# A change to a kernel

A Trainium2 kernel in raw Bass. Each change is traced through the code before it is run; then its result is given, and at the end why.

## The inputs

From the reference program:

~~~python
D_MODEL = 1024
BATCH = 1
SEQ = 1024
DEPTH = 4
DEC_BATCH = 1
DEC_SEQ = 32
PAST_LEN = 512
CHUNK = 64
N_MIXERS = 3
Q_BLOCK = 128
EPS = 1e-6
NEG = -1e30
MIX_W = D_MODEL
MEM_TOKENS = 256
MEM_HEADS = 4
MEM_HEAD_DIM = 64
MEM_W = MEM_HEADS * MEM_HEAD_DIM
BRANCH_W = MIX_W - MEM_W
GATE_W = MIX_W
A_HEADS = 12
A_HEAD_DIM = 64
A_BAND_CHUNKS = 8
A_PAST_ROWS = A_BAND_CHUNKS * CHUNK
A_REL_CLIP = 128
B_HEADS = 6
B_HEAD_DIM = 64
B_V_DIM = 2 * B_HEAD_DIM
C_HEADS = 12
C_NOPE = 64
C_ROPE = 32
C_V = 64
C_Q_LORA = 384
C_KV_LORA = 256
ROPE_BASE = 10000.0
N_A = (DEPTH + 2) // 3
N_B = (DEPTH + 1) // 3
N_C = DEPTH // 3
IN_A = 3 * A_HEADS * A_HEAD_DIM + MEM_W + GATE_W
IN_B = 2 * B_HEADS * 2 * B_HEAD_DIM + B_HEADS * B_V_DIM + MEM_W + GATE_W
IN_C = C_Q_LORA + C_KV_LORA + C_ROPE + MEM_W + GATE_W
kernel_name = "hybrid_chunk_stream_encoder_step"
~~~

The reference program's inputs, by name, type and shape:

~~~text
x_prompt: float32 [1, 1024, 1024]
x_sample: float32 [1, 32, 1024]
cache_a_k: float32 [2, 1, 512, 12, 64]
cache_a_v: float32 [2, 1, 512, 12, 64]
cache_b_k: float32 [1, 1, 512, 6, 2, 64]
cache_b_v: float32 [1, 1, 512, 6, 128]
cache_c_lat: float32 [1, 1, 512, 256]
cache_c_rope: float32 [1, 1, 512, 32]
cache_mem_k: float32 [4, 1, 256, 4, 64]
cache_mem_v: float32 [4, 1, 256, 4, 64]
mem_prompt: float32 [1, 256, 1024]
norm_g: float32 [4, 1024]
final_g: float32 [1024]
mem_norm_g: float32 [4, 1024]
w_mem_kv: float32 [4, 1024, 512]
w_out: float32 [4, 1024, 1024]
w_in_a: float32 [2, 1024, 3584]
rel_bias_a: float32 [2, 257, 12]
w_in_b: float32 [1, 1024, 3584]
lambda_b: float32 [1, 4, 64]
subln_g_b: float32 [1, 128]
w_in_c: float32 [1, 1024, 1952]
q_norm_g_c: float32 [1, 384]
kv_norm_g_c: float32 [1, 256]
w_uq_c: float32 [1, 384, 1152]
w_ukv_c: float32 [1, 256, 1536]
~~~

## The kernel

This version passes the check below. Parts that the changes do not touch are left out, as marked.

~~~python
import math
from contextlib import ExitStack
import numpy as np
import concourse.bass as bass
from concourse import mybir
F32 = mybir.dt.float32
F32R = mybir.dt.float32r
ALU = mybir.AluOpType
ACT = mybir.ActivationFunctionType
D = 1024
KT = D // 128
SEQ, DEC, PAST = 1024, 32, 512
TOK = SEQ + DEC
KEYS = TOK + PAST
MEMT = 256
CHUNK_TOK = TOK // 3
CHUNK_KEY = KEYS // 4
DEPTH, CHUNK = 4, 64
BAND = 640
EPS = 1e-6
NEG = -1e30
Q_LORA, KV_LORA, ROPE = 384, 256, 32
SCALE_64 = 64.0 ** -0.5
SCALE_C = 96.0 ** -0.5
KINDS = "ABCA"
LAM_INIT = 0.8 - 0.6 * math.exp(-0.3 * 1)
PASSES = ((0, 0), (0, 1), (1, 0))
PV_PASSES = ((0, 0), (1, 0), (0, 1))
G_NORM, G_FINAL, G_MEM, G_SUB, G_Q, G_KV = 0, 32, 40, 72, 73, 76
N_GAINS = 78
PROB = 4928
class Tile:
    def __init__(self, q0, rows, segs, bias0):
        self.q0, self.rows, self.segs, self.bias0 = q0, rows, segs, bias0
        self.width = segs[-1][1] + segs[-1][2]
class Chunk:
    def __init__(self, cells, rects, mults):
        self.cells, self.rects, self.mults = cells, rects, mults
class Unit:
    def __init__(self, job, g, tiles, chunks, q0, qn):
        self.job, self.g, self.tiles, self.chunks = job, g, tiles, chunks
        self.q0, self.qn = q0, qn
        self.size = 2 * sum(t.width for t in tiles)
        self.decoded = g == 4
class Job:
    def __init__(self, n, kind, layer, index, tile):
        self.n, self.kind, self.layer, self.index, self.tile = n, kind, layer, index, tile
        self.v_turned, self.sides = [], {}
        self.units = units_of(self)
class Side:
    def __init__(self, n, weight, k_tiles, what, a, cols, dst, job, chunk, chunks, bank):
        self.n, self.weight, self.k_tiles, self.what = n, weight, k_tiles, what
        self.a, self.cols, self.dst, self.job = a, cols, dst, job
        self.chunk, self.chunks, self.bank = chunk, chunks, bank
        self.before = None
def key_segments(first, count):
    return [(first + a, a, min(512, count - a)) for a in range(0, count, 512)]
def token_chunks(total, size):
    return [(a, min(size, total - a)) for a in range(0, total, size)]
def prompt_tiles(kind, g):
    tiles, spans = [], []
# ... lines 62 to 76 left out
    chunks = []
    if kind == "B":
        listed = [(b, (0, 1)) for b in both] + [(b, (t,)) for t in range(2) for b in alone[t]]
# ... lines 80 to 110 left out
    kind = job.kind
# ... lines 112 to 126 left out
    tiles = [Tile(SEQ, DEC, segs, 384 if kind == "B" else 0)]
    return Unit(job, 4, tiles, [Chunk(cells, rects, mults)], SEQ, DEC)
def units_of(job):
    out = []
    for g in (0, 1, 2, 3) if job.kind == "M" else (1, 2, 0, 3):
        tiles, spans = prompt_tiles(job.kind, g)
        out.append(Unit(job, g, tiles, prompt_chunks(job.kind, spans), 256 * g, 256))
    return out + [decoded_unit(job)]
V_TURNS = {"M": [(0, [0, 128, 256, 384], 128)]}
V_TURNS["A"] = V_TURNS["B"] = [(0, [0, 128, 256, 384], 128), (4, [512, 640, 768, 896], 128), (12, [SEQ], DEC)]
V_TURNS["C"] = V_TURNS["A"] + [(8, [TOK, TOK + 128, TOK + 256, TOK + 384], 128)]
THIRDS, QUARTERS, KEY_QUARTERS = (token_chunks(TOK, CHUNK_TOK), token_chunks(TOK, TOK // 4),
                                  token_chunks(KEYS, CHUNK_KEY))
OPERANDS = {
    "M": [("mq", KT, THIRDS)],
    "A": [("q", KT, THIRDS), ("k", KT, THIRDS), ("v", KT, THIRDS)],
    "C": [("uqe", 3, THIRDS), ("uqo", 3, QUARTERS), ("ck", 2, KEY_QUARTERS), ("cv", 2, KEY_QUARTERS)],
}
OPERANDS["B"] = OPERANDS["A"]
BESIDE = {"M": (0, 1, 1, 0, 0), "A": (2, 1, 3, 2, 1), "B": (2, 1, 3, 2, 1), "C": (3, 3, 5, 3, 1)}
AHEAD = {"M": 1, "A": 0, "B": 0, "C": 0}
OUT_ORDER = (6, 7, 0, 1, 2, 3, 4, 5)
OUT_EARLY = (6,)
class Plan:
    def __init__(self):
        self.order = []
        self.weights = []
        self.sides = []
# ... lines 155 to 164 left out
    def phase(self, name, **more):
        more["before"] = dict(turns=self.n_turns, scores=self.n_scores, unit=self.unit_done,
                              side=self.sides[-1] if self.sides else None)
        self.order.append(("phase", self.n_phases, name, more))
        self.n_phases += 1
    def weight(self, source, index, k_tiles, late=False):
        n = len(self.weights)
        self.weights.append((source, index, k_tiles, late))
        return n
    def used(self, *weights):
        for w in weights:
            if w + 2 < len(self.weights) and not self.weights[w + 2][3]:
                self.split(w + 2)
    def split(self, n):
        self.order.append(("wsplit", n))
        if n + 2 < len(self.weights) and not self.weights[n + 2][3]:
            self.order.append(("wload", n + 2))
    def job(self, kind, layer, index, tile):
        j = Job(len(self.jobs), kind, layer, index, tile)
        j.before = self.jobs[-1] if self.jobs else None
        j.stored_before = self.stored
        if kind in "AB":
# ... lines 187 to 201 left out
        return j
    def side(self, weight, k_tiles, what, a, cols, dst, job, chunk, chunks, bank):
        s = Side(len(self.sides), weight, k_tiles, what, a, cols, dst, job, chunk, chunks, bank)
        s.before, s.unit_before = self.bank_held[bank], self.unit_done
        self.bank_held[bank] = s
        self.sides.append(s)
        return s
    def operand_sides(self, job, bank_of):
        out = []
        for what, kt, chunks in OPERANDS[job.kind]:
            w = job.operand_weights[what]
            job.sides[what] = [self.side(w, kt, what, a, n, None, job, c, len(chunks), bank_of(len(out) + c))
                               for c, (a, n) in enumerate(chunks)]
            out += job.sides[what]
        return out
    def part(self, s, part, parts):
        self.order.append(("part", s, part, parts))
        if part == parts - 1 and s.chunk == s.chunks - 1 and s.what != "mem":
            if s.what in ("k", "v"):
                self.order.append((s.what + "store", s.job))
            self.last_side[s.weight] = s
            self.used(s.weight)
    def scores(self, u, t):
        tile = u.tiles[t]
        n = self.n_scores
        self.n_scores += 1
        banks = (0, 1) if tile.width > 512 else (t % 2,)
        found = [self.score_bank[b] for b in banks if self.score_bank[b] is not None]
        for b in banks:
            self.score_bank[b] = n
        tile.n, tile.after, tile.at = n, max(found) if found else None, 512 * banks[0]
        self.order.append(("S", u, t))
    def times_v(self, u, c):
        if c == 0:
            u.o_before = self.bank_held[0]
            self.bank_held[0] = u
        self.order.append(("pv", u, c))
    def turn(self, u, c):
        u.chunks[c].a, u.chunks[c].p = self.n_turns, self.n_pairs
        self.n_turns += 1
        self.n_pairs += 1
        self.order.append(("turn", u, c))
    def v_turn(self, job, v):
        job.v_turned.append(self.n_turns)
        self.n_turns += 1
        self.order.append(("vt", job, v))
    def memory(self, layer, t):
        self.part(self.side(None, KT, "mem", 0, MEMT, 4 * layer + t, None, t, 4, t % 2), 0, 1)
    def sum_of_squares(self, u):
        u.sum_turn = self.n_turns
        self.sum_turns[self.n_turns] = u
        self.n_turns += 1
        self.order.append(("bsum", u))
    def stream(self, jobs, late=()):
        order = self.order
# ... lines 257 to 268 left out
        if first.kind in "AB":
            order.append(("vconv", first))
        order += [("N", units[0], 0), ("N", units[0], 1)]
        listed = []
# ... lines 273 to 299 left out
        order = self.order
        job, n = u.job, len(u.chunks)
# ... lines 302 to 366 left out
def course():
# ... lines 368 to 370 left out
    for layer, kind in enumerate(KINDS):
        x = dict(kind=kind)
        tiles = [p.weight("w8", w8 + i, KT) for i in (0, 1, 2, 3, 4, 5, 6, 8, 7, 9)]
        x["gates"], x["mq"] = tiles[:7] + tiles[8:9], tiles[7:8] + tiles[9:]
        w8 += 10
        if kind == "C":
            x["latents"] = [p.weight("w8", w8 + i, KT) for i in range(6)]
            w8 += 6
            x["pairs"] = [dict(uqe=p.weight("wc_q", 2 * i, 3), uqo=p.weight("wc_q", 2 * i + 1, 3),
                               ck=p.weight("wc_kv", 2 * i, 2), cv=p.weight("wc_kv", 2 * i + 1, 2))
                          for i in range(6)]
        else:
            x["pairs"] = [{what: p.weight("w8", w8 + 3 * i + c, KT) for c, what in enumerate("qkv")}
                          for i in range(6)]
            w8 += 18
        x["out"] = [p.weight("w8", w8 + i, KT, late=kind == "C" and i < 2) for i in range(KT)]
        w8 += KT
        layers.append(x)
    p.phase("memload", layer=0)
    p.phase("xload")
    p.order += [("wload", 0), ("wload", 1)]
    p.phase("norm", what="mem")
    for t in range(4):
        p.order += [("mnorm", 0, 2 * t), ("mnorm", 0, 2 * t + 1), ("msplit", 0, t)]
    p.split(0)
    for t in range(4):
        p.order += [("xsquare", 2 * t), ("xsquare", 2 * t + 1)]
        if t == 1:
            p.memory(0, 0)
            p.memory(0, 1)
    p.phase("norm", what="h", layer=0)
    ph = p.n_phases - 1
    p.memory(0, 2)
    p.order.append(("hhi", ph, 0))
    p.memory(0, 3)
    p.split(1)
    p.phase("memstore", layer=0)
    p.order += [("hhi", ph, k) for k in range(1, KT)]
    for layer, x in enumerate(layers):
        kind = x["kind"]
        memory = [p.job("M", layer, j, 6 + j) for j in range(2)]
        mixers = [p.job(kind, layer, i, i) for i in range(6)]
# ... lines 413 to 478 left out
    def __init__(self, sem):
        self.sem, self.value, self.final, self.values = sem, 0, 0, {}
    def mark(self, *key, by=1):
        self.value += by
        self.values[key] = self.value
        return self.sem
    def upto(self, *key):
        return self.sem, self.values.get(key, 0) if not self.final else self.values[key]
    def all(self):
        return self.sem, self.final
class Counting:
    def __getattr__(self, name):
        return self
    def __call__(self, *args, **more):
        return self
def encoder(nc, x_in, mem_in, w8, wc_q, wc_kv, gains_in, lambda_in, rel_in, kcache, vcache, lat_cache,
# ... lines 495 to 498 left out
    def sbuf(name, free, dtype=F32, at=None):
        size = 4 * int(np.prod(free))
        where = place[0] if at is None else at
        if at is None:
            place[0] += -(-size // 32) * 32
        return nc.alloc_sbuf_tensor_at(name, [128, *free], dtype, offset=where)
# ... lines 505 to 508 left out
    w_raw = sbuf("w_raw", [2, KT * 128])
    w_hi = sbuf("w_hi", [2, KT * 128], F32R)
    w_lo = sbuf("w_lo", [2, KT * 128], F32R)
# ... lines 512 to 516 left out
    mw_raw = sbuf("mw_raw", [4, KT * 128], F32, at=qkv_at)
    mw_lo = sbuf("mw_lo", [4, KT * 128], F32R, at=qkv_at)
    mw_hi = sbuf("mw_hi", [4, KT * 128], F32R, at=qkv_at + 16 * KT * 128)
# ... lines 520 to 524 left out
    mem_x = sbuf("mem_x", [KT, MEMT], F32, at=place[0])
# ... lines 526 to 549 left out
    h_v = h_flat[:, :].rearrange("p (s k t) -> p s k t", s=2, k=KT)
# ... lines 551 to 561 left out
    def halves_of_v(kind, rows, block, n):
        if kind == "B":
            return [split_v(v_flat[0:rows, 128 * (13 * x + block):128 * (13 * x + block + n)]) for x in range(2)]
        return v_hi[0:rows, block:block + n, :, 0:64], v_lo[0:rows, block:block + n]
    pairs = lambda x: x.rearrange("p (a b) -> p a b", a=2)
# ... lines 567 to 570 left out
    s_ps = [ctx.enter_context(nc.psum_tensor(f"scores{i}", [128, 1024], F32)) for i in range(2)]
    t_ps = [ctx.enter_context(nc.psum_tensor(f"turned{i}", [128, 512], F32)) for i in range(2)]
    acc = [ctx.enter_context(nc.psum_tensor(f"acc{i}", [128, 512], F32)) for i in range(2)]
    pair_banks = [s_ps[i // 2][:, 512 * (i % 2):512 * (i % 2) + 512] for i in range(4)] + [t[:, :] for t in t_ps]
    signals = []
    def signal(name):
        signals.append(Signal(ctx.enter_context(nc.semaphore(name))))
        return signals[-1]
    consts_loaded = signal("consts_loaded")
    ones_set, lam_dots, lam_exps, lam_set = (signal(n) for n in ("ones_set", "lam_dots", "lam_exps", "lam_set"))
    mem_loaded, rstd_stored = signal("mem_loaded"), signal("rstd_stored")
    mw_loaded = [signal(f"mw_loaded{i}") for i in range(4)]
    mw_hi_made, mw_lo_made = signal("mw_hi_made"), signal("mw_lo_made")
    mem_normed, mem_hi_made, mem_lo_made = signal("mem_normed"), signal("mem_hi_made"), signal("mem_lo_made")
    w_loaded = [signal(f"w_loaded{i}") for i in range(2)]
    whi_made, wlo_made = signal("whi_made"), signal("wlo_made")
    side_ready, side_read, side_turned = signal("side_ready"), signal("side_read"), signal("side_turned")
    pair_ready, pair_read = signal("pair_ready"), signal("pair_read")
# ... lines 589 to 600 left out
    b_squared, b_summed, b_logged, b_rooted = (signal(n) for n in ("b_squared", "b_summed", "b_logged", "b_rooted"))
    b_normed = signal("b_normed")
    squared, summed, logged, rooted = signal("squared"), signal("summed"), signal("logged"), signal("rooted")
    x_squared, x_summed = [signal(f"x_squared{i}") for i in range(2)], signal("x_summed")
    out_sq_added = signal("out_sq_added")
    normed, normed_hi, normed_lo = signal("normed"), signal("normed_hi"), signal("normed_lo")
    normed_stored = [signal(f"normed_stored{i}") for i in range(2)]
    y_hi, y_lo = signal("y_hi"), signal("y_lo")
    x_reloaded = [signal(f"x_reloaded{f}") for f in range(KT)]
    out_ready, out_added, x_stored = signal("out_ready"), signal("out_added"), signal("x_stored")
    memkv_stored, rotated = signal("memkv_stored"), signal("rotated")
    latcache_loaded, rope_loaded, latcache_hi, latcache_lo = (
        signal(n) for n in ("latcache_loaded", "rope_loaded", "latcache_hi", "latcache_lo"))
    keys_roped = signal("keys_roped")
    plan = course()
    out_tile = {w: (m["layer"], f) for t in plan.order if t[0] == "phase" and t[2] == "out"
                for m in (t[3],) for f, w in enumerate(m["weights"])}
    pair_weights = {w: (t[3]["layer"], i) for t in plan.order if t[0] == "phase" and t[2] == "pair"
                    for i, w in enumerate(t[3]["weights"])}
    def norm_plan(what, layer):
        if what == "mem":
            return [mem_x[:, k, :] for k in range(KT)], D, [(0, MEMT)], []
        if what == "h":
            return [], D, THIRDS, [(y_sb[:, k, :], G_NORM + 8 * layer + k, h_v[:, 0, k, :], h_v[:, 1, k, :], None)
                                   for k in range(KT)]
        if what == "final":
            return [], D, THIRDS, [(y_sb[:, k, :], G_FINAL + k, None, None, y_out[k * 128:(k + 1) * 128, :])
                                   for k in range(KT)]
        if what == "cq":
            return [c_tmp[:, k, :] for k in range(3)], Q_LORA, THIRDS, [
                (c_tmp[:, k, :], G_Q + k, cq_v[:, 0, k, :], cq_v[:, 1, k, :], None) for k in range(3)]
        return [c_tmp[:, 3 + k, :] for k in range(2)], KV_LORA, THIRDS, [
            (c_tmp[:, 3 + k, :], G_KV + k, lat_v[:, 0, k, 0:TOK], lat_v[:, 1, k, 0:TOK],
             lat_out[k * 128:(k + 1) * 128, :]) for k in range(2)]
    def norm_slot(n):
        return raw[n % 2][:, 0:TOK], 2
    def key_parts(job, part):
        if job.kind == "M":
            return (slice(0, 256), slice(0, 2 * MEMT)) if part == 0 else (slice(256, TOK), None)
        return (slice(0, 512), slice(0, 512)) if part == 0 else (slice(512, TOK), slice(512, KEYS))
# ... lines 641 to 654 left out
    def moving(s):
        if s.what == "mem":
            return lambda x, k: (mem_hi, mem_lo)[x][:, k, :]
        src = cq_v if s.what in ("uqe", "uqo") else lat_v if s.what in ("ck", "cv") else h_v
        return lambda x, k: src[:, x, k, s.a:s.a + s.cols]
    def stationary(s):
        if s.what == "mem":
            return mw_hi[:, s.dst % 4, :], mw_lo[:, s.dst % 4, :]
        return w_hi[:, s.weight % 2, :], w_lo[:, s.weight % 2, :]
    def stat_at(u, t):
        return 4 * (u.n % 2) + 2 * t
    def sum_square(u, t):
        at = 32 + 2 * (u.n % 4) + t
        return stat[0:u.tiles[t].rows, at:at + 1]
    def last_turn(job):
        return job.v_turned[-1]
    def sync_program(sp):
        for dst, src in ((ident[:, :], ident_in), (gains[:, :], gains_in), (slopes[:, :], slope_in),
                         (lam[:, :], lambda_in.partition_broadcast(128))):
            sp.dma_start(dst, src).then_inc(consts_loaded.mark("consts", by=16), 16)
        norm_key = None
        for item in plan.order:
            name = item[0]
            if name == "wload":
                n = item[1]
                source, index, kt, late = plan.weights[n]
                if late:
                    sp.wait_ge(*operand_lo.upto(plan.last_job[KINDS.index("C")].n, 1))
                if n >= 2:
                    sp.wait_ge(*wlo_made.upto(n - 2))
                src = dict(w8=w8, wc_q=wc_q, wc_kv=wc_kv)[source][index]
                sp.dma_start(w_raw[:, n % 2, 0:128 * kt], src).then_inc(w_loaded[n % 2].mark(n, by=16), 16)
            elif name == "phase":
                _, ph, what, more = item
                if what == "norm":
                    norm_key = ph
                    if more["what"] == "mem":
                        sp.wait_ge(*rooted.upto(ph))
                        sp.dma_start(rstd_scr, mem_rstd[:, :]).then_inc(rstd_stored.mark("mem", by=16), 16)
                    for n, step in enumerate(norm_plan(more["what"], more.get("layer", 0))[3]):
                        if step[4] is not None:
# ... lines 696 to 698 left out
                elif what == "memload":
                    layer = more["layer"]
                    if layer:
                        sp.wait_ge(*pv_done.upto(more["before"]["unit"].chunks[-1].p))
                        sp.wait_ge(*rstd_stored.upto("mem"))
                        sp.dma_start(mem_rstd[:, :], rstd_scr).then_inc(mem_loaded.mark("rstd", layer, by=16), 16)
                    sp.dma_start(mem_x[:, :, :], mem_in).then_inc(mem_loaded.mark(layer, by=16), 16)
                    for t in range(4):
                        sp.dma_start(mw_raw[:, t, :], w8[4 * layer + t]).then_inc(mw_loaded[t].mark(layer, by=16), 16)
                elif what == "xload":
                    for f in range(KT):
                        sp.dma_start(y_sb[:, f, :], x_in[:, f, :]).then_inc(x_reloaded[f].mark("x", by=16), 16)
                elif what == "memstore":
                    layer = more["layer"]
                    sp.wait_ge(*side_read.upto(more["before"]["side"].n))
                    sp.dma_start(memkv_out[:, 4 * layer:4 * layer + 4, :], mem_kv[:, :, :]).then_inc(
                        memkv_stored.mark(layer, by=16), 16)
                elif what == "operands":
                    sp.wait_ge(*normed_lo.upto(norm_key, KT - 1))
                    sp.wait_ge(*memkv_stored.upto(more["layer"]))
                    wide = 1024 if more["kind"] == "C" else MEMT
                    sp.dma_start(bias[:, 0:wide], cmask_in[:, 0:wide]).then_inc(
                        bias_loaded.mark("mask", more["layer"], by=16), 16)
                elif what == "latents":
                    sp.wait_ge(*o_read.upto(more["before"]["unit"].n))
                    sp.dma_start(c_cache[:, :, :], lat_cache).then_inc(latcache_loaded.mark("lat", by=16), 16)
                    sp.dma_start(rope_sb[:, :], rope_in).then_inc(rope_loaded.mark("rope", by=16), 16)
                    sp.dma_start(raw[1][64:96, TOK:KEYS], rope_cache).then_inc(rope_loaded.mark("rope", by=16), 16)
                elif what == "key_rope":
                    sp.wait_ge(*rotated.upto("keys", 2))
                    sp.dma_start(rope_out, raw[1][64:96, 0:TOK]).then_inc(k_stored.mark("rope", by=16), 16)
                elif what == "out":
                    layer = more["layer"]
# ... lines 732 to 734 left out
                    for f in range(KT):
                        sp.wait_ge(*y_lo.upto(layer, f))
                        sp.dma_start(y_sb[:, f, :], src[:, f, :]).then_inc(x_reloaded[f].mark(layer, by=16), 16)
            elif name == "kload":
                job = item[1]
# ... lines 740 to 795 left out
    def scalar_program(act):
# ... lines 797 to 799 left out
        norm_before = None
# ... lines 801 to 828 left out
                dst = raw[1 if what == "k" else 0][:, cols]
            act.activation(dst, src[:, 0:s.cols], func, scale=scale).then_inc(side_read.mark(s.n), 1)
        def norm(ph, what, layer):
            tiles, width, chunks, steps = norm_plan(what, layer)
            n = sum(c for _, c in chunks)
            if norm_before is not None and tiles:
                act.wait_ge(*normed_lo.upto(*norm_before))
            if what == "mem":
                act.wait_ge(*mem_loaded.upto(0))
            for k, tile in enumerate(tiles):
                if k >= 2:
                    act.wait_ge(*summed.upto(ph, k - 2))
                if what == "lat" and k < 2:
                    act.wait_ge(*normed_lo.upto(*norm_before))
                act.activation(raw[k % 2][:, 0:n], tile, ACT.Square).then_inc(squared.mark(ph, k), 1)
            if tiles:
                act.wait_ge(*summed.upto(ph, len(tiles) - 1))
            elif what == "h" and layer == 0:
                act.wait_ge(*x_summed.upto(KT - 1))
            else:
# ... lines 849 to 855 left out
            for i, step in enumerate(steps):
                if what != "h" and step[2] is not None:
                    act.wait_ge(*normed.upto(ph, i))
                    act.activation(step[2], norm_slot(i)[0], ACT.Copy).then_inc(normed_hi.mark(ph, i), 1)
            return (ph, len(steps) - 1) if steps else norm_before
        for item in plan.order:
# ... lines 862 to 1024 left out
    def vector_program(dve):
# ... lines 1026 to 1033 left out
        dve.scalar_tensor_tensor(out=neg_lam, in0=small[:, 6:7], scalar=-LAM_INIT, in1=small[:, 5:6],
                                 op0=ALU.add, op1=ALU.subtract).then_inc(lam_set.mark(0), 1)
        dve.tensor_scalar(sub_gain, gains[:, G_SUB:G_SUB + 1], 1.0 - LAM_INIT, None, ALU.mult).then_inc(lam_set.mark(1), 1)
        dve.wait_ge(*lam_set.upto(1))
        norm_key = None
        last_gate = None
        def low_half_of_y(layer, k):
            dve.wait_ge(*y_hi.upto(layer, k))
            dve.tensor_tensor(h_v[:, 1, k, :], y_sb[:, k, :], h_v[:, 0, k, :].bitcast(F32),
                              ALU.subtract).then_inc(y_lo.mark(layer, k), 1)
        def rotate(key, x, dst, tmp):
            dve.tensor_tensor(tmp[64:96], x[96:128], rope_v[96:128], ALU.mult)
            dve.tensor_tensor(dst[64:96], x[64:96], rope_v[64:96], ALU.mult).then_inc(rotated.mark(*key, 1), 1)
            dve.wait_ge(*rotated.upto(*key, 1))
            dve.tensor_tensor(dst[64:96], dst[64:96], tmp[64:96], ALU.add).then_inc(rotated.mark(*key, 2), 1)
        for item in plan.order:
            name = item[0]
            if name == "phase":
                _, ph, what, more = item
                if what == "norm":
                    norm_key = ph
                    kind = more["what"]
                    _, _, _, steps = norm_plan(kind, more.get("layer", 0))
                    if steps:
                        dve.wait_ge(*rooted.upto(ph))
                    else:
                        mem_key = ph
                    for n, (tile, g, hi, _, store) in enumerate(steps):
                        w = tile.shape[-1]
                        slot, slots = norm_slot(n)
                        if n >= slots and hi is not None:
                            dve.wait_ge(*normed_lo.upto(ph, n - slots))
                        if n >= 2 and store is not None:
                            dve.wait_ge(*normed_stored[n % 2].upto(ph, n - 2))
                        dve.scalar_tensor_tensor(out=slot, in0=tile, scalar=gains[:, g:g + 1], in1=rstd[:, 0:w],
                                                 op0=ALU.mult, op1=ALU.mult).then_inc(normed.mark(ph, n), 1)
                elif what == "latent_cache":
                    dve.wait_ge(*side_read.upto(more["before"]["side"].n))
                    dve.wait_ge(*latcache_loaded.upto("lat"))
                    dve.wait_ge(*rope_loaded.upto("rope"))
                    dve.tensor_copy(lat_v[:, 0, :, TOK:KEYS], c_cache[:, :, :]).then_inc(latcache_hi.mark(0), 1)
                elif what == "key_rope":
                    dve.wait_ge(*normed_stored[0].upto(norm_key, 0))
                    dve.wait_ge(*normed_stored[1].upto(norm_key, 1))
                    dve.wait_ge(*normed_lo.upto(norm_key, 1))
                    rotate(("keys",), pairs(c_tmp[:, 5, :]), pairs(raw[1][:, 0:TOK]), pairs(raw[0][:, 0:TOK]))
                    dve.wait_ge(*rotated.upto("keys", 2))
                    for i, keys in enumerate((k_sp, ko_v)):
                        for row in (64, 96):
                            dve.tensor_copy(keys[row:row + 32, 0, :], raw[1][64:96, :]).then_inc(keys_roped.mark("hi", i), 1)
                    for i, keys in enumerate((k_sp, ko_v)):
                        dve.wait_ge(*keys_roped.upto("hi", i))
                        dve.tensor_tensor(keys[64:96, 1, :], raw[1][64:96, :], keys[64:96, 0, :].bitcast(F32),
                                          ALU.subtract).then_inc(keys_roped.mark("first lo", i), 1)
                    for i, keys in enumerate((k_sp, ko_v)):
                        dve.wait_ge(*keys_roped.upto("first lo", i))
                        dve.tensor_copy(keys[96:128, 1, :], keys[64:96, 1, :].bitcast(F32)).then_inc(keys_roped.mark("lo"), 1)
                    dve.wait_ge(*k_stored.upto("rope"))
                elif what == "out":
# ... lines 1093 to 1112 left out
                        dst = qo_raw[:, s.a // half, s.a % half:s.a % half + s.cols]
                    if s.chunk == 0:
                        dve.wait_ge(*operand_lo.upto(s.job.before.n, 1))
                    dve.wait_ge(*side_ready.upto(s.n))
                    dve.scalar_tensor_tensor(out=dst, in0=acc[s.bank][:, 0:s.cols], scalar=SCALE_C, in1=rope_sb[:, cols],
                                             op0=ALU.mult, op1=ALU.mult).then_inc(side_turned.mark(s.n), 1)
            elif name == "xsquare" and item[1] % 2 == 1:
                f = item[1]
                dve.wait_ge(*x_reloaded[f].upto("x"))
                if f == 1:
                    dve.wait_ge(*rooted.upto(mem_key))
                else:
                    dve.wait_ge(*x_summed.upto(f - 2))
# ... lines 1126 to 1128 left out
            elif name == "mnorm":
                _, layer, k = item
                g = G_MEM + 8 * layer + k
                dve.wait_ge(*rooted.upto(mem_key))
                dve.wait_ge(*mem_loaded.upto(layer))
                dve.scalar_tensor_tensor(out=mem_x[:, k, :], in0=mem_x[:, k, :], scalar=gains[:, g:g + 1],
                                         in1=mem_rstd[:, :], op0=ALU.mult, op1=ALU.mult).then_inc(
                    mem_normed.mark(layer, k), 1)
                if layer == 0:
                    dve.wait_ge(*mem_hi_made.upto(layer, k))
                    dve.tensor_tensor(mem_lo[:, k, :], mem_x[:, k, :], mem_hi[:, k, :].bitcast(F32),
                                      ALU.subtract).then_inc(mem_lo_made.mark(layer, k), 1)
            elif name == "outtile":
                _, layer, f, _ = item
# ... lines 1143 to 1247 left out
    def pool_program(pool):
        norm_key = None
        pool.memset(ones[:, :], 1.0)
        pool.memset(eps_sb, EPS).then_inc(ones_set.mark(0), 1)
        for item in plan.order:
            name = item[0]
            if name == "wsplit":
                n = item[1]
                wide = 128 * plan.weights[n][2]
                pool.wait_ge(*whi_made.upto(n))
                pool.tensor_tensor(w_lo[:, n % 2, 0:wide], w_raw[:, n % 2, 0:wide],
                                   w_hi[:, n % 2, 0:wide].bitcast(F32), ALU.subtract).then_inc(wlo_made.mark(n), 1)
            elif name == "phase":
                _, ph, what, more = item
                if what == "norm":
                    norm_key = ph
                    for n, (_, _, hi, lo, _) in enumerate(norm_plan(more["what"], more.get("layer", 0))[3]):
                        if hi is not None:
                            pool.wait_ge(*normed_hi.upto(ph, n))
                            pool.tensor_tensor(lo, norm_slot(n)[0], hi.bitcast(F32),
                                               ALU.subtract).then_inc(normed_lo.mark(ph, n), 1)
                elif what == "operands" and more["kind"] == "C":
                    pool.wait_ge(*normed_hi.upto(norm_key, KT - 1))
                    pool.wait_ge(*memkv_stored.upto(more["layer"]))
                    pool.memset(v_hi[:, :, :, 64:128].bitcast(F32), 1.0).then_inc(ones_set.mark("values"), 1)
                elif what == "latent_cache":
                    pool.wait_ge(*latcache_hi.upto(0))
                    pool.tensor_tensor(lat_v[:, 1, :, TOK:KEYS], c_cache[:, :, :], lat_v[:, 0, :, TOK:KEYS].bitcast(F32),
                                       ALU.subtract).then_inc(latcache_lo.mark(0), 1)
            elif name == "msplit":
                _, layer, t = item
                pool.wait_ge(*mw_hi_made.upto(layer, t))
                pool.tensor_tensor(mw_lo[:, t, :], mw_raw[:, t, :], mw_hi[:, t, :].bitcast(F32),
                                   ALU.subtract).then_inc(mw_lo_made.mark(layer, t), 1)
            elif name == "mnorm" and item[1] > 0:
                _, layer, k = item
                pool.wait_ge(*mem_hi_made.upto(layer, k))
                pool.tensor_tensor(mem_lo[:, k, :], mem_x[:, k, :], mem_hi[:, k, :].bitcast(F32),
                                   ALU.subtract).then_inc(mem_lo_made.mark(layer, k), 1)
            elif name == "conv":
                _, job, part = item
                for i, (x, hi, lo) in enumerate(splits_of(job, part)):
                    pool.wait_ge(*operand_hi.upto(job.n, part, i))
                    pool.tensor_tensor(lo, x, hi.bitcast(F32), ALU.subtract).then_inc(operand_lo.mark(job.n, part), 1)
            elif name == "vconv":
                job = item[1]
                pool.wait_ge(*vcached_hi.upto(job.n))
                hi, lo = halves_of_v(job.kind, 128, 8, 4)
                pool.tensor_tensor(lo, cached_v, hi.bitcast(F32), ALU.subtract).then_inc(vcached_lo.mark(job.n), 1)
            elif name == "square":
                _, layer, f = item
# ... lines 1299 to 1302 left out
    def tensor_program(pe):
        pe.wait_ge(*consts_loaded.upto("consts"))
        pe.wait_ge(*ones_set.upto(0))
        norms = {}
        def held_free(held):
            if isinstance(held, Side):
                pe.wait_ge(*(side_turned if held.what in ("uqe", "uqo") else side_read).upto(held.n))
            elif held is not None:
                pe.wait_ge(*(o_gated if held.job.kind == "C" else o_read).upto(held.n))
        def turn_free(a):
            if a in plan.sum_turns:
                pe.wait_ge(*b_logged.upto(plan.sum_turns[a].n))
            elif a >= 0:
                pe.wait_ge(*turned_lo.upto(a))
        def sums(chunks, squares, first, last):
            for c, (a, n) in enumerate(chunks):
                ins = pe.matmul(pair_banks[c][:, 0:n], ones[:, :], squares[:, a:a + n], start=first, stop=last)
            return ins
        def pair(weights, x, ks, hi_ready, lo_ready, key, made):
            for w in weights:
                pe.wait_ge(*whi_made.upto(w))
            passes = ((0, 0), (1, 0), (0, 1))
            for k in ks:
                pe.wait_ge(*hi_ready.upto(key, k))
                listed = [(y, i) for y in range(3) for i in range(2)]
                if k == ks[-1]:
                    pe.wait_ge(*lo_ready.upto(key, k))
                    listed.sort(key=lambda yi: yi[1])
                for y, i in listed:
                    (ws, xs), w = passes[y], weights[i]
                    if xs == 1 and i == 0:
                        pe.wait_ge(*lo_ready.upto(key, k))
                    if ws == 1 and k == ks[0]:
                        pe.wait_ge(*wlo_made.upto(w))
                    for c, (a, n) in enumerate(THIRDS):
                        ins = pe.matmul(pair_banks[3 * i + c][:, 0:n], (w_hi, w_lo)[ws][:, w % 2, 128 * k:128 * k + 128],
                                        x[:, xs, k, a:a + n], start=k == ks[0] and y == 0, stop=k == ks[-1] and y == 2)
                        if k == ks[-1] and y == 2:
                            ins.then_inc(made(i, c), 1)
        for item in plan.order:
            name = item[0]
            if name == "phase":
                _, ph, what, more = item
                before = more.get("before")
                if what == "norm":
                    norms[more["what"]] = ph
                    tiles, _, chunks, _ = norm_plan(more["what"], more.get("layer", 0))
                    if tiles and before["scores"]:
                        pe.wait_ge(*scores_biased.upto(before["scores"] - 1, 1))
                    for k in range(len(tiles)):
                        pe.wait_ge(*squared.upto(ph, k))
                        if more["what"] == "lat" and k == 0:
                            pe.wait_ge(*rooted.upto(norms["cq"]))
                        sums(chunks, raw[k % 2], k == 0, k == len(tiles) - 1).then_inc(summed.mark(ph, k), 1)
                elif what == "pair":
                    layer = more["layer"]
                    pair(more["weights"], h_v, range(KT), normed_hi, normed_lo, norms["h"], lambda i, c: pair_ready.mark(layer, 3 * i + c))
                elif what == "key_rope":
                    pe.wait_ge(*normed_lo.upto(norms["cq"], 2))
                    pe.wait_ge(*normed_lo.upto(norms["lat"], 1))
                    pe.wait_ge(*latcache_lo.upto(0))
                elif what == "out":
                    layer = more["layer"]
# ... lines 1366 to 1371 left out
            elif name == "outtile":
                _, layer, f, w = item
                pe.wait_ge(*whi_made.upto(w))
                for c, (a, n) in enumerate(THIRDS):
                    i = 3 * f + c
                    if i >= 8:
                        pe.wait_ge(*out_added.upto(layer, (i - 2) // 3, (i - 2) % 3))
                    for y, (ws, xs) in enumerate(PASSES):
                        if c == 0 and ws == 1:
                            pe.wait_ge(*wlo_made.upto(w))
                        for k in range(KT):
                            ins = pe.matmul(acc[i % 2][:, 0:n], (w_hi, w_lo)[ws][:, w % 2, 128 * k:128 * k + 128],
# ... lines 1384 to 1523 left out
def _feature_tiles(x):
    t, f = x.shape
    return x.T.reshape(f // 128, 128, t).transpose(1, 0, 2)
def _weight_tile(w, columns):
    k = w.shape[0] // 128
    return w[:, columns].reshape(k, 128, 128).transpose(1, 0, 2).reshape(128, k * 128)
# ... lines 1530 to 1544 left out
    return dict(ident=np.eye(128, dtype=np.float32), dist=dist, cmask=cmask, rope=rope,
                slopes=np.ascontiguousarray(np.broadcast_to(slopes, (128, 6))))
def kernel(**inputs):
# ... lines 1548 to 1555 left out
    for layer in range(DEPTH):
        w8 += [_weight_tile(a["w_mem_kv"][layer], cols(128 * t)) for t in range(4)]
    swapped = np.r_[ROPE // 2:ROPE, 0:ROPE // 2]
    for layer, kind in enumerate(KINDS):
# ... lines 1560 to 1581 left out
        mem_in=_feature_tiles(a["mem_prompt"][0]),
        w8=np.stack(w8),
        wc_q=np.stack([_weight_tile(uq[:, h], cols(0)) for h in range(12)]),
        wc_kv=np.stack([_weight_tile(ukv[:, p, :, part].reshape(KV_LORA, 128), cols(0))
                        for p in range(6) for part in range(2)]),
# ... lines 1587 to 1601 left out
    for name in list(arrays):
        arrays[name] = np.ascontiguousarray(arrays[name])
        aps[name] = nc.dram_tensor(name, arrays[name].shape, F32, kind="ExternalInput").ap()
    for name, shape in outs.items():
        aps[name] = nc.dram_tensor(name, shape, F32, kind="ExternalOutput").ap()
    aps["x_scr"] = [nc.dram_tensor(f"x_scr{i}", (128, KT, TOK), F32, kind="Internal").ap() for i in range(DEPTH - 1)]
    aps["rstd_scr"] = nc.dram_tensor("rstd_scr", (128, MEMT), F32, kind="Internal").ap()
# ... lines 1609 to 1625 left out
~~~

## The check

Each version is built for the chip and then run in the instruction-level simulator with its race detector on. The run must end, and the outputs must be finite and agree with the reference within bounds. A version can fail by a data race, a semaphore race, a deadlock, NaN or inf, wrong values, a read of memory that it has not written, or a refusal by the build. The simulator fills memory that was never written with NaN and refuses most reads of bytes that still belong to an earlier tile. The race detector takes semaphore waits and drains, with what follows from them, as order. Queue order serves between TensorE's matmuls and transposes, except in the row-tile case below; on another engine it does not order a compute instruction's write after an earlier compute instruction's read, whatever the distance. It also counts as data races, when nothing orders them, two engines on one PSUM bank and 32-partition quadrant, reads included; two matmuls from different row tiles of one tiling mode into one bank and quadrant; and two Pool instructions in which different Q7 cores both read or both write the same 16 partitions, the cores being counted from each operand's start partition. A wait on an engine's compute instruction covers its earlier compute instructions. Most reads of SBUF or PSUM bytes last written under another tensor's name are refused, padding included.

## Change 1, to the kernel above

~~~diff
--- before.py
+++ after.py
@@ -143,6 +143,8 @@
     "C": [("uqe", 3, THIRDS), ("uqo", 3, QUARTERS), ("ck", 2, KEY_QUARTERS), ("cv", 2, KEY_QUARTERS)],
 }
 OPERANDS["B"] = OPERANDS["A"]
+C_ORDER = [("uqe", 0), ("ck", 0), ("uqe", 1), ("uqe", 2), ("ck", 1), ("uqo", 0), ("ck", 2), ("uqo", 1), ("ck", 3),
+           ("uqo", 2), ("uqo", 3), ("cv", 0), ("cv", 1), ("cv", 2), ("cv", 3)]
 BESIDE = {"M": (0, 1, 1, 0, 0), "A": (2, 1, 3, 2, 1), "B": (2, 1, 3, 2, 1), "C": (3, 3, 5, 3, 1)}
 AHEAD = {"M": 1, "A": 0, "B": 0, "C": 0}
 OUT_ORDER = (6, 7, 0, 1, 2, 3, 4, 5)
@@ -207,12 +209,15 @@
         self.sides.append(s)
         return s
     def operand_sides(self, job, bank_of):
+        listed = [(what, kt, c, len(chunks), a, n) for what, kt, chunks in OPERANDS[job.kind]
+                  for c, (a, n) in enumerate(chunks)]
+        if job.kind == "C":
+            listed.sort(key=lambda x: C_ORDER.index((x[0], x[2])))
         out = []
-        for what, kt, chunks in OPERANDS[job.kind]:
-            w = job.operand_weights[what]
-            job.sides[what] = [self.side(w, kt, what, a, n, None, job, c, len(chunks), bank_of(len(out) + c))
-                               for c, (a, n) in enumerate(chunks)]
-            out += job.sides[what]
+        for what, kt, c, chunks, a, n in listed:
+            s = self.side(job.operand_weights[what], kt, what, a, n, None, job, c, chunks, bank_of(len(out)))
+            job.sides.setdefault(what, []).append(s)
+            out.append(s)
         return out
     def part(self, s, part, parts):
         self.order.append(("part", s, part, parts))
@@ -376,8 +381,8 @@
         if kind == "C":
             x["latents"] = [p.weight("w8", w8 + i, KT) for i in range(6)]
             w8 += 6
-            x["pairs"] = [dict(uqe=p.weight("wc_q", 2 * i, 3), uqo=p.weight("wc_q", 2 * i + 1, 3),
-                               ck=p.weight("wc_kv", 2 * i, 2), cv=p.weight("wc_kv", 2 * i + 1, 2))
+            x["pairs"] = [dict(uqe=p.weight("wc_q", 2 * i, 3), ck=p.weight("wc_kv", 2 * i, 2),
+                               uqo=p.weight("wc_q", 2 * i + 1, 3), cv=p.weight("wc_kv", 2 * i + 1, 2))
                           for i in range(6)]
         else:
             x["pairs"] = [{what: p.weight("w8", w8 + 3 * i + c, KT) for c, what in enumerate("qkv")}
@@ -390,20 +395,21 @@
     p.phase("xload")
     p.order += [("wload", 0), ("wload", 1)]
     p.phase("norm", what="mem")
+    p.order += [("xsquare", 0)]
     for t in range(4):
         p.order += [("mnorm", 0, 2 * t), ("mnorm", 0, 2 * t + 1), ("msplit", 0, t)]
+        p.order += [("xsquare", f) for f in ((1,), (2, 3), (4,), (5,))[t]]
+    p.memory(0, 0)
     p.split(0)
-    for t in range(4):
-        p.order += [("xsquare", 2 * t), ("xsquare", 2 * t + 1)]
-        if t == 1:
-            p.memory(0, 0)
-            p.memory(0, 1)
+    p.order += [("xsquare", 6)]
+    p.memory(0, 1)
+    p.split(1)
+    p.order += [("xsquare", 7)]
     p.phase("norm", what="h", layer=0)
     ph = p.n_phases - 1
     p.memory(0, 2)
     p.order.append(("hhi", ph, 0))
     p.memory(0, 3)
-    p.split(1)
     p.phase("memstore", layer=0)
     p.order += [("hhi", ph, k) for k in range(1, KT)]
     for layer, x in enumerate(layers):
@@ -669,6 +675,7 @@
     def last_turn(job):
         return job.v_turned[-1]
     def sync_program(sp):
+        sp.dma_start(mem_x[:, :, :], mem_in).then_inc(mem_loaded.mark(0, by=16), 16)
         for dst, src in ((ident[:, :], ident_in), (gains[:, :], gains_in), (slopes[:, :], slope_in),
                          (lam[:, :], lambda_in.partition_broadcast(128))):
             sp.dma_start(dst, src).then_inc(consts_loaded.mark("consts", by=16), 16)
@@ -702,7 +709,8 @@
                         sp.wait_ge(*pv_done.upto(more["before"]["unit"].chunks[-1].p))
                         sp.wait_ge(*rstd_stored.upto("mem"))
                         sp.dma_start(mem_rstd[:, :], rstd_scr).then_inc(mem_loaded.mark("rstd", layer, by=16), 16)
-                    sp.dma_start(mem_x[:, :, :], mem_in).then_inc(mem_loaded.mark(layer, by=16), 16)
+                    if layer:
+                        sp.dma_start(mem_x[:, :, :], mem_in).then_inc(mem_loaded.mark(layer, by=16), 16)
                     for t in range(4):
                         sp.dma_start(mw_raw[:, t, :], w8[4 * layer + t]).then_inc(mw_loaded[t].mark(layer, by=16), 16)
                 elif what == "xload":
@@ -1058,7 +1066,7 @@
                         dve.wait_ge(*rooted.upto(ph))
                     else:
                         mem_key = ph
-                    for n, (tile, g, hi, _, store) in enumerate(steps):
+                    for n, (tile, g, hi, lo, store) in enumerate(steps):
                         w = tile.shape[-1]
                         slot, slots = norm_slot(n)
                         if n >= slots and hi is not None:
@@ -1067,6 +1075,11 @@
                             dve.wait_ge(*normed_stored[n % 2].upto(ph, n - 2))
                         dve.scalar_tensor_tensor(out=slot, in0=tile, scalar=gains[:, g:g + 1], in1=rstd[:, 0:w],
                                                  op0=ALU.mult, op1=ALU.mult).then_inc(normed.mark(ph, n), 1)
+                        if kind == "h":
+                            for m in [n - 1] * (n > 0) + [n] * (n == len(steps) - 1):
+                                dve.wait_ge(*normed_hi.upto(ph, m))
+                                dve.tensor_tensor(steps[m][3], norm_slot(m)[0], steps[m][2].bitcast(F32),
+                                                  ALU.subtract).then_inc(normed_lo.mark(ph, m), 1)
                 elif what == "latent_cache":
                     dve.wait_ge(*side_read.upto(more["before"]["side"].n))
                     dve.wait_ge(*latcache_loaded.upto("lat"))
@@ -1116,6 +1129,16 @@
                     dve.wait_ge(*side_ready.upto(s.n))
                     dve.scalar_tensor_tensor(out=dst, in0=acc[s.bank][:, 0:s.cols], scalar=SCALE_C, in1=rope_sb[:, cols],
                                              op0=ALU.mult, op1=ALU.mult).then_inc(side_turned.mark(s.n), 1)
+            elif name == "wsplit" and item[1] < 2:
+                n = item[1]
+                dve.wait_ge(*whi_made.upto(n))
+                dve.tensor_tensor(w_lo[:, n, :], w_raw[:, n, :], w_hi[:, n, :].bitcast(F32),
+                                  ALU.subtract).then_inc(wlo_made.mark(n), 1)
+            elif name == "msplit" and item[1] == 0:
+                _, layer, t = item
+                dve.wait_ge(*mw_hi_made.upto(layer, t))
+                dve.tensor_tensor(mw_lo[:, t, :], mw_raw[:, t, :], mw_hi[:, t, :].bitcast(F32),
+                                  ALU.subtract).then_inc(mw_lo_made.mark(layer, t), 1)
             elif name == "xsquare" and item[1] % 2 == 1:
                 f = item[1]
                 dve.wait_ge(*x_reloaded[f].upto("x"))
@@ -1251,7 +1274,7 @@
         pool.memset(eps_sb, EPS).then_inc(ones_set.mark(0), 1)
         for item in plan.order:
             name = item[0]
-            if name == "wsplit":
+            if name == "wsplit" and item[1] >= 2:
                 n = item[1]
                 wide = 128 * plan.weights[n][2]
                 pool.wait_ge(*whi_made.upto(n))
@@ -1262,7 +1285,7 @@
                 if what == "norm":
                     norm_key = ph
                     for n, (_, _, hi, lo, _) in enumerate(norm_plan(more["what"], more.get("layer", 0))[3]):
-                        if hi is not None:
+                        if hi is not None and more["what"] != "h":
                             pool.wait_ge(*normed_hi.upto(ph, n))
                             pool.tensor_tensor(lo, norm_slot(n)[0], hi.bitcast(F32),
                                                ALU.subtract).then_inc(normed_lo.mark(ph, n), 1)
@@ -1274,7 +1297,7 @@
                     pool.wait_ge(*latcache_hi.upto(0))
                     pool.tensor_tensor(lat_v[:, 1, :, TOK:KEYS], c_cache[:, :, :], lat_v[:, 0, :, TOK:KEYS].bitcast(F32),
                                        ALU.subtract).then_inc(latcache_lo.mark(0), 1)
-            elif name == "msplit":
+            elif name == "msplit" and item[1] > 0:
                 _, layer, t = item
                 pool.wait_ge(*mw_hi_made.upto(layer, t))
                 pool.tensor_tensor(mw_lo[:, t, :], mw_raw[:, t, :], mw_hi[:, t, :].bitcast(F32),
~~~

### Trace

1. The hunks, in order.
- `C_ORDER`: a new list of 15 (operand, chunk) pairs.
- `operand_sides`: for kind C the sides are created in that order. It touches `side` numbers, `bank_of` and the `acc` banks.
- `x["pairs"]` of C: weight numbers become uqe, ck, uqo, cv, which touches the `w_raw`/`w_hi`/`w_lo` slots.
- `course` start: xsquare items interleave with mnorm/msplit, and memory(0,0), memory(0,1), split(0) and split(1) move.
- Sync: the layer 0 `mem_x` DMA goes first, and `memload` issues it only for layers above 0.
- Vector, norm phase: for "h" it also makes the low halves and marks `normed_lo`.
- Vector: it takes `wsplit` for n < 2 (`wlo_made`) and `msplit` for layer 0 (`mw_lo_made`).
- Pool: it drops exactly those items and the "h" low halves, and keeps cq and lat on `normed_lo`.

2. C_ORDER. Each operand's chunks stay in rising order (uqe 0,1,2; ck 0..3; uqo 0..3; cv 0..3), so `setdefault(...).append` keeps the list index equal to the chunk. The last chunks fall at positions 3, 8, 10 and 14: uqe, ck, uqo, cv. `part` calls `used` there, and the new weight numbers w, w+1, w+2, w+3 have the same order. Slots are w%2, so uqo reuses uqe's slot, and its first side (position 5) follows uqe's last (position 3), where `self.split(w + 2)` is appended. The stream lines that spread the parts are left out, so their interleaving is not judged.

3. Opening order. Is every xsquare present once? 0 before the loop; t=0 gives 1, t=1 gives 2 and 3, t=2 gives 4, t=3 gives 5; then 6 and 7. That is 0 to 7 in rising order. Vector's f=1 still waits `rooted.upto(mem_key)`, and later odd ones wait `x_summed.upto(f - 2)`. The even tiles' code and the PE's branch are left out.

4. `mem_x` DMA. `mem_loaded.mark(0, by=16)` is still sync's first mark on that semaphore, worth 16. Nothing uses those bytes earlier in the program. The load is not duplicated, because of `if layer:`. Closed.

5. `msplit` and `wsplit` ownership. The msplit tuple is ("msplit", layer, t), so `item[1] == 0` against `item[1] > 0` divides by layer. The wsplit tuple holds n, divided at 2. Weights 0 and 1 are w8 tiles with kt 8, so the full `[:, n, :]` width is written by their load. The operands are SBUF fp32 starting at partition 0, legal on Vector.

6. Now two engines increment one semaphore, so the numbering must be followed. `Signal.mark` does `self.value += by` and stores `self.values[key] = self.value`. Each engine program walks the whole of `plan.order`, so numbers follow the program-by-program tracing order, not execution time. The code calling the programs is left out, so both possible orders are taken.

7. `wlo_made`: if Vector is numbered before Pool, weights 0 and 1 get values 1 and 2, and Pool's n=2 gets 3. Could Pool's n=2 overtake Vector's n=1? split(2) comes from `used`, after use of the opening weights, whose matmuls wait for `wlo_made`. With that numbering, time order and number order agree. `mw_lo_made` likewise has layer 0 first with 1..4, and later layers after.

8. `normed_lo`: Vector marks "h" in every layer. With KINDS = "ABCA" there are four layers of KT = 8 steps: layer 0 takes 1..8, layer 1 9..16, layer 2 17..24, layer 3 25..32. Pool then marks only the norms with `hi is not None and more["what"] != "h"`: cq has 3 steps and lat 2. With Vector numbered first these become cq 33, 34, 35 and lat 36, 37. "final" has hi None and adds nothing.

9. In time, cq and lat belong to layer 2, the C layer, ahead of layer 3's "h". Vector at cq:
- n=0 and n=1 write the two slots and mark `normed`.
- n=2 meets `if n >= slots and hi is not None: dve.wait_ge(*normed_lo.upto(ph, n - slots))` with slots = 2, that is key (ph, 0), value 33.
The increments available by then are 24 from "h" layers 0 to 2, plus Pool's cq 0 and 1: 26 in all. Pool's third waits `normed_hi.upto(ph, 2)`, for which Scalar waits `normed.upto(ph, 2)`, which is exactly the instruction Vector is blocked ahead of. The other missing increments are Pool's two for lat, behind that third in its stream, and Vector's own layer 3 marks, further down the same stream. 26 < 33 for ever.

10. Is the other numbering order a rescue? If Pool were traced first, cq and lat would take 1..5 and layer 0's "h" 6..13. Vector at layer 0, n=2 waits for (ph, 0) = 6, while it alone has incremented at most once; Pool's five lie in layer 2. That also hangs, only earlier. A counting pass followed by a final pass gives the same numbers, since `upto` merely looks up `self.values[key]`.

11. Does something fail sooner? At layer 0, Vector's interleaving is n=0, n=1, lo 0, then n=2 waiting for its own lo 0 (value 1): satisfied. Lo 1 waits `normed_hi`, which Scalar makes in the hhi items after memory(0,3); those memory sides need `mw_lo_made`, made by Vector earlier. No cycle there. The slot rewrite at n waits on lo n-2, which orders the write after the read. Pool's first `normed_lo` increment follows Vector's cq `normed`, later than the 24, so no earlier wait is met by a stray increment. The old waits of PE and sync on `normed_lo` for "h" remain by key.

12. Weighing. The reordered C operands and the opening show no fault in the printed lines. The split of `normed_lo` between Vector and Pool gives cq and lat numbers that count layer 3's increments before they can happen, and the wait at cq n=2 is unreachable on every schedule. The forecast is a hang in the C layer's cq norm.

Verdict before the run: it deadlocks (chance of passing: 4 in 100).

### Result

The version deadlocked.

~~~text
DeadlockException: Deadlock detected!
simulate(): machine quiescent with 21 timeline(s) still parked — deadlock:
  core 0 I-11573: parked on SemWait { wait: SyncWait { sync_type: semaphore, id: 164, ant_name: Some("normed_hi"), wait_mode: sem_ge_imm, wait_value: Some(27), wait_reg: None }, receive_overhead_ns: 35 }
  core 0 I-24533: parked on SemWait { wait: SyncWait { sync_type: semaphore, id: 155, ant_name: Some("squared"), wait_mode: sem_ge_imm, wait_value: Some(28), wait_reg: None }, receive_overhead_ns: 12 }
  core 0 I-3729: parked on SemWait { wait: SyncWait { sync_type: semaphore, id: 163, ant_name: Some("normed"), wait_mode: sem_ge_imm, wait_value: Some(27), wait_reg: None }, receive_overhead_ns: 8 }
[cut]
~~~

## Trying a fix

Steps 8 to 10 found this. In the message, normed_hi 27 is Pool's wait for cq's third half and normed 27 is Scalar's for the Vector product ahead of it: 24 "h" marks plus 3. The normed_lo wait lies in the cut part.

~~~diff
--- before.py
+++ after.py
@@ -485,4 +485,5 @@
     def __init__(self, sem):
         self.sem, self.value, self.final, self.values = sem, 0, 0, {}
+        self.beside = None
     def mark(self, *key, by=1):
         self.value += by
@@ -490,4 +491,6 @@
         return self.sem
     def upto(self, *key):
+        if self.beside is not None and key in self.beside.values:
+            return self.beside.upto(*key)
         return self.sem, self.values.get(key, 0) if not self.final else self.values[key]
     def all(self):
@@ -611,4 +614,6 @@
     out_sq_added = signal("out_sq_added")
     normed, normed_hi, normed_lo = signal("normed"), signal("normed_hi"), signal("normed_lo")
+    latent_lo = signal("latent_lo")
+    normed_lo.beside = latent_lo
     normed_stored = [signal(f"normed_stored{i}") for i in range(2)]
     y_hi, y_lo = signal("y_hi"), signal("y_lo")
@@ -1289,5 +1294,5 @@
                             pool.wait_ge(*normed_hi.upto(ph, n))
                             pool.tensor_tensor(lo, norm_slot(n)[0], hi.bitcast(F32),
-                                               ALU.subtract).then_inc(normed_lo.mark(ph, n), 1)
+                                               ALU.subtract).then_inc(latent_lo.mark(ph, n), 1)
                 elif what == "operands" and more["kind"] == "C":
                     pool.wait_ge(*normed_hi.upto(norm_key, KT - 1))
~~~

Pool's cq and lat halves count 1 to 5 on latent_lo, while Vector's "h" halves alone count on normed_lo; every lookup by key, including any in left-out lines, reaches its producer's semaphore. Vector's cq wait then needs only Pool's first half. One semaphore is added. The reordered C operands, whose stream lines are left out, run for the first time, so a hidden race or wait cycle there is the main risk. Chance of passing: 64 in 100.

The patched version passed the check.

The run confirms that separate counts for Pool's and Vector's halves remove the deadlock, and that the reordered C operands pass with them; the patched version was not run on a chip. It cures the fault and gives up nothing of the change, at the cost of one semaphore. Which wait `squared` 28 belongs to turns on counts in left-out lines.

## Why change 1 failed

A wait value above the count that can be reached while that wait blocks is never met. The value here follows from `Signal.mark`, which numbers increments in the order in which the engine programs are traced. The Trainium skill's page on debugging hangs lists unsatisfiable semaphore waits as a cause, so a chip would be expected to hang too (not run). In the passing kernel Pool alone marked `normed_lo`, in plan order.

The trace in hindsight. The forecast was right, for the real cause. Steps 8 and 9 decided it, and both hold.

Step 6 rested on left-out lines for the order in which the programs are traced. The message settles it: the run reached the cq norm, so step 10's alternative of a hang in layer 0 did not occur. Step 2's interleaving of parts and step 3's even tiles also rested on left-out lines. The patched version keeps both reorderings and the splits of `wlo_made` and `mw_lo_made` between Vector and Pool, and it passes, so those doubts are closed for the simulator only.

To carry over. When part of a semaphore's increments moves to another engine and the wait values are counted while the programs are traced one after another, number every mark in tracing order and compare it with the order in which the marks can happen. A split by earliest items can hold where the engine that takes them is traced first, as with `wlo_made`; an interleaved one gives numbers out of time order, so each wait on it has to be checked, and with `normed_lo` the cq wait failed.
